# A change to a kernel

A Trainium2 kernel in raw Bass. Each change is traced through the code before it is run; then its result is given, and at the end why.

## The inputs

From the reference program:

~~~python
D_MODEL = 1024
BATCH = 1
SEQ = 512
DEPTH = 2
GRID_W = 64
HEAD_DIM = 64
QBLK = 128
EPS = 1e-6
NEG_INF = -1e30
ROPE_THETA = 10000.0
A_HEADS = 4
A_WIN_R = 8
A_WIN_C = 16
A_COL_BLK = 16
A_KEY_COLS = 32
B_HEADS = 4
B_KV_HEADS = 2
B_WINDOW = 128
T5_BUCKETS = 32
T5_MAX_DIST = 128
C_HEADS = 4
C_KV_HEADS = 2
D_HEADS = 4
D_Q_LORA = 256
D_KV_LORA = 128
D_NOPE = 64
D_ROPE = 32
D_V = 64
N_BRANCH = 4
BRANCH_W = 256
D_FF = ((8 * D_MODEL + 3 * 256 - 1) // (3 * 256)) * 256
A_W = A_HEADS * HEAD_DIM
B_QW = B_HEADS * HEAD_DIM
B_KVW = B_KV_HEADS * HEAD_DIM
C_QW = C_HEADS * HEAD_DIM
C_KVW = C_KV_HEADS * HEAD_DIM
IN_SPLITS = (A_W, A_W, A_W, B_QW, B_KVW, B_KVW, C_QW, C_KVW, C_KVW,
             D_Q_LORA, D_KV_LORA, D_ROPE, N_BRANCH * D_MODEL)
IN_WIDTH = sum(IN_SPLITS)
kernel_name = 'hybrid_gated_encoder_block'
_drawn_inputs = setup_inputs
def setup_inputs(seed: int = 0) -> dict:
    key = jax.random.key(seed)
    ks = jax.random.split(key, 20)
    f32 = jnp.float32
    def nrm(k, shape, scale):
        return jax.random.normal(k, shape, f32) * scale
    def gain(k, shape):
        return 1.0 + 0.05 * jax.random.normal(k, shape, f32)
    return {
        'x': nrm(ks[0], (BATCH, SEQ, D_MODEL), 1.0),
        'w_in': nrm(ks[1], (DEPTH, D_MODEL, IN_WIDTH), D_MODEL ** -0.5),
        'a_rpb': nrm(ks[2], (DEPTH, A_HEADS, 2 * A_WIN_R - 1, 2 * A_WIN_C - 1), 0.5),
        'b_sink': nrm(ks[3], (DEPTH, B_HEADS), 1.0),
        't5_bias': nrm(ks[4], (T5_BUCKETS, B_HEADS), 0.5),
        'c_q_norm': gain(ks[5], (DEPTH, HEAD_DIM)),
        'c_k_norm': gain(ks[6], (DEPTH, HEAD_DIM)),
        'd_q_norm': gain(ks[7], (DEPTH, D_Q_LORA)),
        'd_kv_norm': gain(ks[8], (DEPTH, D_KV_LORA)),
        'd_w_q_up': nrm(ks[9], (DEPTH, D_Q_LORA, D_HEADS * (D_NOPE + D_ROPE)), D_Q_LORA ** -0.5),
        'd_w_kv_up': nrm(ks[10], (DEPTH, D_KV_LORA, D_HEADS * (D_NOPE + D_V)), D_KV_LORA ** -0.5),
        'w_branch': nrm(ks[11], (DEPTH, N_BRANCH, BRANCH_W, D_MODEL), BRANCH_W ** -0.5),
        'w_out': nrm(ks[12], (DEPTH, D_MODEL, D_MODEL), D_MODEL ** -0.5),
        'ln_pre_mix': gain(ks[13], (DEPTH, D_MODEL)),
        'ln_post_mix': gain(ks[14], (DEPTH, D_MODEL)),
        'ln_pre_ffn': gain(ks[15], (DEPTH, D_MODEL)),
        'ln_post_ffn': gain(ks[16], (DEPTH, D_MODEL)),
        'ffn_w_gu': nrm(ks[17], (DEPTH, D_MODEL, 2 * D_FF), D_MODEL ** -0.5),
        'ffn_w_down': nrm(ks[18], (DEPTH, D_FF, D_MODEL), D_FF ** -0.5),
    }
def setup_inputs(seed=0):
    import zlib
    import numpy as np
    out = dict(_drawn_inputs(seed))
    spreads = {}
    factors = {'b_sink': 8.0, 'c_q_norm': 3.47, 'c_k_norm': 3.959, 'd_q_norm': 2.903}
    for name, (base, spread) in spreads.items():
        noise = np.random.default_rng([zlib.crc32(name.encode()), seed]).standard_normal(out[name].shape)
        drawn = base * np.exp(spread * noise) if base else spread * noise
        out[name] = __import__('jax').numpy.asarray(drawn.astype(out[name].dtype))
    for name, factor in factors.items():
        out[name] = (out[name] * factor).astype(out[name].dtype)
    return out
~~~

## The kernel

This version passes the check below. Parts that the changes do not touch are left out, as marked.

~~~python
from contextlib import ExitStack
import numpy as np
import concourse.bass as bass
from concourse import mybir
ALU = mybir.AluOpType
ACT = mybir.ActivationFunctionType
AX = mybir.AxisListType
F32 = mybir.dt.float32
F32R = mybir.dt.float32r
I32 = mybir.dt.int32
P = 128
DM = 1024
KD = DM // P
S = 512
NT = S // P
L = 2
HD = 64
GRID_W, ROWS = 64, 8
DFF = 2816
KF = DFF // P
# ... lines 21 to 27 left out
PIECES = []
# ... lines 29 to 34 left out
N_OUT, N_GU, N_DOWN = 4, KF, 2 * KD
OUT0 = N_FIRST
GU0 = OUT0 + N_OUT
DOWN0 = GU0 + N_GU
PIECES += [(f"out{j}", 2048) for j in range(N_OUT)] + [(f"gu{j}", 2048) for j in range(N_GU)]
PIECES += [(f"down{d}{h}", 1408) for d in range(KD) for h in range(2)]
NP_ = len(PIECES)
PIECE = {name: n for n, (name, _) in enumerate(PIECES)}
KH = KF // 2
# ... lines 44 to 51 left out
DOWNM0 = GUM0 + 2 * KF
# ... lines 53 to 76 left out
SPLIT = [("h", "pre_mix", d) for d in range(KD)]
for _b in BR:
    SPLIT += dict(D=[("latent", c) for c in range(3)] + [("V", "D", t) for t in range(NT)]
# ... lines 80 to 83 left out
    for _h in range(4):
        SPLIT += [("prob", _b, _h, k) for k in range(NT)]
        SPLIT += [("o", _b, _h // 2)] if _h % 2 else []
SPLIT += [("merged", d) for d in range(KD)] + [("h", "pre_ffn", d) for d in range(KD)]
ACT0 = len(SPLIT)
SPLIT += [("act", j) for j in range(KF)]
SPLIT_AT = {n: i for i, n in enumerate(SPLIT)}
N_SPLIT = len(SPLIT)
COPY = [f"Dlat{t}" for t in range(NT)] + [f"Dq{t}" for t in range(NT)] + [f"Dk{t}" for t in range(NT)] + ["Cq0", "Cq1", "Ckv0", "Ckv1"]
COPY_AT = {n: i for i, n in enumerate(COPY)}
N_COPY = len(COPY)
# ... lines 95 to 116 left out
    before, now = GATE_POINTS[b][point:point + 2]
# ... lines 118 to 144 left out
def program(nc, stream, x_in, const_in, params_in, rpb_in, t5_in, hot_in, out):
# ... lines 146 to 188 left out
    act_hi = sb("act_hi", [P, KF, S], F32R, Z)
    act_lo = sb("act_lo", [P, KF, S], F32R, Z + 44 * K)
# ... lines 191 to 226 left out
    with ExitStack() as ctx:
# ... lines 228 to 267 left out
        summed = sem("summed")
        factor_done = sem("factor_done")
        scaled = sem("scaled")
        x_dve = sem("x_dve")
        x_pool = sem("x_pool")
        ffn_tanh = sem("ffn_tanh")
        ffn_scaled = sem("ffn_scaled")
        ffn_gate = sem("ffn_gate")
        ffn_up = sem("ffn_up")
        ffn_full = sem("ffn_full")
        latents = sem("latents")
        c_ready = sem("c_ready")
        v_clear = sem("v_clear")
        chain = sem("chain")
        t5_sem = sem("t5_sem")
        t5_mm = sem("t5_mm")
        t5_copied = sem("t5_copied")
        t5_ready = sem("t5_ready")
        rpb_sem = sem("rpb_sem")
        rpb_in_place = sem("rpb_in_place")
        waited = sem("waited")
        stored = sem("stored")
        def value_place(part, b, t):
            place = part[:, t, :, :].rearrange("p a (c d) -> p a c d", d=HD)[:, :, 0:3:2, :]
            return place if b in "AD" else place[:, 0]
        block = ctx.enter_context(nc.Block())
        @block.sync
        def _(sp):
            def load(l, n, slot, size):
# ... lines 297 to 312 stand in the diff
                if d < FFN_DVE:
                    sp.wait_ge(x_dve, at(L, N_X, X0 + d + 1))
                else:
                    sp.wait_ge(x_pool, at(L, KD, d - FFN_DVE + 1))
                sp.dma_start(out[:, d, :], x[:, d, :]).then_inc(stored, 16)
            sp.wait_ge(stored, 16 * KD)
        @block.gpsimd
        def _(pool):
            pool.sem_inc(piece_split, 2)
            pool.sem_inc(x_pool, X0)
            def split(l, n, slot, size, freed):
                pool.wait_ge(piece_in[slot], l * (8 * NP_) + (n // 2 if isinstance(n, int) else n[1]) * 16 + 16)
                pool.wait_ge(*freed)
                pool.sem_inc(waited, 1)
                pool.tensor_scalar(w_hi[:, slot, 0:size], raw[:, slot, 0:size], 1.0, 0.0, ALU.mult, ALU.add).then_inc(piece_hi, 1)
                m = n if isinstance(n, int) else n[0]
                pool.wait_ge(piece_hi, l * NP_ + m + 1)
                pool.tensor_tensor(w_lo[:, slot, 0:size], raw[:, slot, 0:size], w_hi[:, slot, 0:size].bitcast(F32),
                                   ALU.subtract).then_inc(piece_split, 1)
            ends = dict(Dup=(work_done, "Dkv3"),
                        Aq=(work_done, "Aq1"), Ak=(work_done, "Ak1"), Av=(work_done, "Av1"), Bq=(work_done, "Bq1"),
                        Bkv=(work_done, "Bv"), Cq=(work_done, "Cq1"), Ckv=(work_done, "Ckv1"))
            def free_after(l, n):
                name = PIECES[n][0]
                if name == "Dlat0":
                    return lat_half, at(l, 1, 1)
                if name == "Dlat1":
                    return pv_done, at(l, 9, 1)
                if name in ends:
                    return work_done, at(l, N_WORK, WORK_AT[ends[name][1]] + 1)
                if name.startswith("out"):
                    return main_done, at(l, N_MAIN, WOUT0 + 2 * int(name[3:]) + 2 + 1)
# ... lines 345 to 363 stand in the diff
                    pool.wait_ge(scaled, at(l, 2 * KD, KD + i + 1))
                    pool.tensor_tensor(x[:, d, :], x[:, d, :], kept_h[:, d, :], ALU.add).then_inc(x_pool, 1)
        @block.tensor
        def _(pe):
            pe.sem_inc(main_done, 1)
            pe.wait_ge(t5_loaded, 32)
            pe.matmul(work[0][0:4, :], t5[:, :], hot[:, :], start=True, stop=True).then_inc(t5_mm, 1)
            pe.wait_ge(t5_copied, 1)
            def three(dst, a_hi, a_lo, b_hi, b_lo, first, last, **kw):
                pe.matmul(dst, a_hi, b_hi, start=first, stop=False, **kw)
                pe.matmul(dst, a_hi, b_lo, start=False, stop=False, **kw)
                return pe.matmul(dst, a_lo, b_hi, start=False, stop=last, **kw)
            def wait_piece(l, n):
                pe.wait_ge(piece_split, at(l, NP_, n + 3))
            def wait_split(l, name):
                pe.wait_ge(lo_done, at(l, N_SPLIT, SPLIT_AT[name] + 1))
            def wait_main(l, m):
                if m < 2:
                    return
                kind, b, j = MAIN[m - 2]
                pe.wait_ge(gate_scaled if kind == "gate" else y_used, at(l, 4 * KD, KD * BR.index(b) + j + 1))
            def wait_work(l, w):
                p = w - 3
                if p < 0:
                    return
                n = WORK[p]
                if n[0] == "score":
                    q = 16 * BR.index(n[1]) + 4 * n[2] + n[3]
                    pe.wait_ge(max_done if banded(n[1]) else exp_done, at(l, 64, q + 1))
# ... lines 393 to 396 left out
                elif n in COPY:
# ... lines 398 to 404 left out
            def wait_turn(l, t):
# ... lines 406 to 411 left out
                elif n[1] == "pre_ffn":
                    pe.wait_ge(ffn_up, at(l, KF, KF + 2))
# ... lines 414 to 525 left out
                               pt_lo[:, k % 2, a:z], h % 2 == 0 and k == 0, h % 2 == 1 and k == NT - 1, skip_group_check=True)
                    if h % 2 == 1 and k == NT - 1:
                        mm.then_inc(pv_done, 1)
                turn_prob(0)
                gate_steps(l, b, gate_point(b, h, 4))
                turn_prob(1)
                gate_steps(l, b, gate_point(b, h, 5))
                if h == 2:
                    wait_split(l, ("o", b, 0))
                values(0)
                turn_prob(2)
                gate_steps(l, b, gate_point(b, h, 6))
                values(1)
                turn_prob(3)
                gate_steps(l, b, gate_point(b, h, 7))
                values(2)
                values(3)
                gate_steps(l, b, gate_point(b, h, 8))
            def branch_out(l, b):
                n = PIECE[f"branch{b}"]
                wait_piece(l, n)
                for d in range(KD):
                    m = MAIN_AT[("y", b, d)]
                    wait_main(l, m)
                    for k in range(2):
                        if d == 0:
                            wait_split(l, ("o", b, k))
                        a = DM * k + P * d
# ... lines 554 to 560 stand in the diff
                    if k % 4 == 0:
                        wait_piece(l, PIECE[f"Dlat{k // 4}"])
                    wait_split(l, ("h", "pre_mix", k))
                    a, slot = N_LAT * (k % 4), k // 4
                    for t in range(NT):
                        mm = three((work[t] if t < 3 else pv)[:, 0:N_LAT],
                                   h_hi[:, k, P * t:P * t + P], h_lo[:, k, P * t:P * t + P],
                                   w_hi[:, slot, a:a + N_LAT], w_lo[:, slot, a:a + N_LAT], k == 0, k == KD - 1)
                        if k == KD - 1:
                            mm.then_inc(work_done if t < 3 else pv_done, 1)
                    if k == 3:
                        mm.then_inc(lat_half, 1)
                pe.wait_ge(loaded, 16)
                mean_square(l, "pre_mix")
                gate_steps(l, "D", 0)
                spread(l, "pre_mix")
                gate_steps(l, "D", 1)
                for j in range(3):
                    pe.wait_ge(latents, at(l, 4, 1 if j < 2 else 2))
                    turn_tiles(l, ("latent", j), [d_tm[:, t, P * j:P * j + P] for t in range(NT)])
                gate_steps(l, "D", 2)
                n = PIECE["Dup"]
                wait_piece(l, n)
                for t in range(NT):
                    w = WORK_AT[f"Dq{t}"]
                    wait_work(l, w)
                    for j in range(2):
                        if t == 0:
                            wait_split(l, ("latent", j))
# ... lines 590 to 620 left out
                branch_out(l, "A")
                wait_piece(l, PIECE["Bq"])
                for j in range(2):
                    by_feature(l, f"Bq{j}", PIECE["Bq"], P * j, 256)
                wait_piece(l, PIECE["Bkv"])
                by_feature(l, "Bk", PIECE["Bkv"], 0, 256)
                by_feature(l, "Bv", PIECE["Bkv"], P, 256)
                pe.wait_ge(feature_done, at(l, len(FEATURE), FEATURE.index("Bv") + 1))
                for j in range(2):
                    turn_tiles(l, f"Bv{j}", [feature[:, 3, P * t:P * t + P] for t in (2 * j, 2 * j + 1)])
                for h in range(4):
                    if h == 0:
                        wait_split(l, "Bk")
                    head(l, "B", h)
                branch_out(l, "B")
                wait_piece(l, PIECE["Cq"])
                by_token(l, "Cq0", PIECE["Cq"], (0, 1), 0, 256, 256)
                by_token(l, "Cq1", PIECE["Cq"], (2, 3), 0, 256, 256)
                wait_piece(l, PIECE["Ckv"])
                by_token(l, "Ckv0", PIECE["Ckv"], (0, 1), 0, 256, 256)
                by_token(l, "Ckv1", PIECE["Ckv"], (2, 3), 0, 256, 256)
                gate_steps(l, "C", 0)
                for j in range(3):
                    pe.wait_ge(c_ready, at(l, 2, 1 + j // 2))
                    turn_tiles(l, ("C", j), [c_tm[:, t, P * j:P * j + P] for t in range(NT)])
                    gate_steps(l, "C", 1 + j)
                for h in range(4):
                    if h == 0:
# ... lines 649 to 655 stand in the diff
                            m = 2 * s + j
                            if m < 2:
                                pe.wait_ge(y_used, at(l, 4 * KD, 3 * KD + 6 + m + 1))
                            pe.wait_ge(kept_done, l * 2 * KD + 4 * i + m + 1)
                            for k in range(KD):
                                if m == 0:
                                    wait_split(l, ("merged", k))
                                a = 256 * k + P * j
                                mm = three(main[m % 2][:, :], w_hi[:, s, a:a + P], w_lo[:, s, a:a + P],
                                           h_hi[:, k, :], h_lo[:, k, :], k == 0, k == KD - 1)
                            mm.then_inc(main_done, 1)
                mean_square(l, "post_mix")
                spread(l, "post_mix")
                def gate_up(i, s, js, ks=range(KD), first=False):
                    for j in js if ks[0] == 0 else ():
                        pe.wait_ge(ffn_up if j else ffn_scaled, l * KF + 2 * i + s + 1)
                    for k in ks:
                        if first:
                            wait_split(l, ("h", "pre_ffn", k))
                        for j in js:
                            a = 256 * k + P * j
                            mm = three(ffn_bank[s][j][:, :], w_hi[:, s, a:a + P], w_lo[:, s, a:a + P],
                                       h_hi[:, k, :], h_lo[:, k, :], k == 0, k == KD - 1)
                            if k == KD - 1:
                                mm.then_inc(main_done, 1)
                wait_piece(l, GU0)
                gate_up(0, 0, (0, 1), first=True)
                wait_piece(l, GU0 + 1)
                gate_up(0, 1, (0,), range(2))
                mean_square(l, "pre_ffn")
                gate_up(0, 1, (0,), range(2, KD))
# ... lines 687 to 698 stand in the diff
                        for s in range(2):
                            pe.wait_ge(piece_split, l * NP_ + 4 * i + (DOWN0 + 2 * d + s + 3))
                            for k in range(KH):
                                if d == 0:
                                    wait_split(l, ("act", KH * s + k))
                                kk = KH * s + k
                                mm = three(main[d][:, :], w_hi[:, s, P * k:P * k + P], w_lo[:, s, P * k:P * k + P],
                                           act_hi[:, kk, :], act_lo[:, kk, :], kk == 0, kk == KF - 1)
                            mm.then_inc(main_done if s else down_half, 1)
                mean_square(l, "post_ffn")
# ... lines 709 to 715 stand in the diff
            def wait_turn_done(l, name):
# ... lines 717 to 723 stand in the diff
            def keep(l, name):
                i, sc, kept = NORMS.index(name), scratch_of[name], kept_of[name]
                m0 = WOUT0 if name == "post_mix" else DOWNM0
                for d in range(KD):
                    act.wait_ge(main_done, at(l, N_MAIN, m0 + d + 2))
                    if d >= 2:
                        act.wait_ge(summed, at(l, 4 * KD - 2, (KD if name == "post_mix" else 3 * KD - 1) + d - 1))
                    act.activation(sc["sq"][:, d % 2, :], main[d % 2][:, :], ACT.Square).then_inc(squared, 1)
                    act.activation(kept[:, d, :], main[d % 2][:, :], ACT.Copy, scale=param(name, d)).then_inc(kept_done, 1)
            def mixer_input(l):
                for d in range(KD):
                    act.wait_ge(x_loaded[d // 2], 16)
                    act.wait_ge(x_dve, at(l, N_X, X0 + d + 1 if d < FFN_DVE else N_X))
                    if d >= FFN_DVE:
                        act.wait_ge(x_pool, at(l, KD, d - FFN_DVE + 1))
                    hi(l, ("h", "pre_mix", d), h_hi[:, d, :], x[:, d, :], param("pre_mix", d))
                    act.activation(norm_f["sq"][:, d, :], x[:, d, :], ACT.Square).then_inc(squared, 1)
            def ffn_input(l):
                for d in range(KD):
                    if d < MIX_DVE:
                        act.wait_ge(x_dve, at(l, N_X, N_X + d + 1))
                    else:
                        act.wait_ge(x_pool, at(l, KD, X0 + d - MIX_DVE + 1))
                    hi(l, ("h", "pre_ffn", d), h_hi[:, d, :], x[:, d, :], param("pre_ffn", d))
                    act.activation(norm_f["sq"][:, d, :], x[:, d, :], ACT.Square).then_inc(squared, 1)
            def gate_tanh(l, b, point):
                for of, j in gate_tiles(b, point):
                    act.wait_ge(gate_scaled, at(l, 4 * KD, KD * BR.index(of) + j + 1))
                    act.activation(gates_of[of][:, j, :], gates_of[of][:, j, :], ACT.Tanh, scale=0.5).then_inc(tanh_done, 1)
            def value_parts(l, b, t, src, scale=1.0):
                hi(l, ("V", b, t), value_place(v_hi, b, t), src, scale)
            def head(l, b, h):
                q0 = 16 * BR.index(b) + 4 * h
                for t in range(NT):
                    w = WORK_AT[("score", b, h, t)]
                    n = P * len(window(b, t))
                    src = prob[:, t, 0:n] if banded(b) else work[w % 3][:, 0:n]
                    act.wait_ge(max_done, at(l, 64, q0 + t + 1))
                    e = act.activation(prob[:, t, 0:n], src, ACT.Exp, bias=negmax[:, t:t + 1], accum_out=sums[:, t:t + 1])
                    if b == "B":
                        e = act.activation(esink[:, t:t + 1], param("sink", h), ACT.Exp, bias=negmax[:, t:t + 1])
                    e.then_inc(exp_done, 1)
                    for n in gates_after(b, t):
                        gate_tanh(l, b, gate_point(b, h, n))
                for k in range(NT):
                    qs = [q for q in range(NT) if k in window(b, q)]
                    a, z = P * qs[0], P * (qs[-1] + 1)
                    wait_turn_done(l, ("prob", b, h, k))
                    hi(l, ("prob", b, h, k), pt_hi[:, k % 2, a:z], turn[TURN_AT[("prob", b, h, k)] % 2][:, a:z])
                    gate_tanh(l, b, gate_point(b, h, 4 + k))
                if h % 2:
                    act.wait_ge(pv_done, at(l, 9, 1 + 2 * BR.index(b) + h // 2 + 1))
                    dst, src = o_hi[:, h // 2, :], pv[:, :]
                    if b == "B":
                        dst, src = in_blocks(dst), in_sequence(src)
                    hi(l, ("o", b, h // 2), dst, src)
                gate_tanh(l, b, gate_point(b, h, 8))
# ... lines 781 to 792 stand in the diff
                mixer_input(l)
                act.wait_ge(t5_sem, 16 * l + 16)
                act.dma_start(t5_line, bass.AP(tensor=t5_first.tensor, offset=0, ap=[[0, P], [1, 4 * BIAS_X]])).then_inc(t5_sem, 16)
                act.wait_ge(token_ready, at(l, 1, 1))
                act.wait_ge(pv_done, at(l, 9, 1))
                banks = work + [pv]
                for t in range(NT):
                    r = r_token[:, t:t + 1]
                    act.activation(d_sq[:, t, 0:QL], banks[t][:, 0:QL], ACT.Square, scale=r, accum_out=r_in[:, t:t + 1])
                    e = act.activation(d_sq[:, t, QL:384], banks[t][:, QL:384], ACT.Square, scale=r, accum_out=r_in[:, NT + t:NT + t + 1])
                e.then_inc(lat_squared, 1)
                for t in range(NT):
                    assert next(copies) == f"Dlat{t}"
                    act.activation(d_tm[:, t, :], banks[t][:, 0:N_LAT], ACT.Copy, scale=r_token[:, t:t + 1]).then_inc(copied, 1)
                act.wait_ge(t5_sem, 16 * l + 32)
                act.dma_start(bias_b[:, :, :], bass.AP(tensor=t5_line.tensor, offset=P - 1,
                                                       ap=[[4 * BIAS_X - 1, P], [BIAS_X, 4], [1, 384]])).then_inc(t5_ready, 16)
                for j in range(3):
                    wait_turn_done(l, ("latent", j))
                    hi(l, ("latent", j), lat_hi[:, j, :], turn[TURN_AT[("latent", j)] % 2][:, :], param("latent", j))
                for t in range(NT):
                    wait_work_done(l, f"Dq{t}")
                    copy(l, f"Dq{t}", dq_tm[:, t, :], work[WORK_AT[f"Dq{t}"] % 3][:, 0:384])
                act.wait_ge(v_clear, at(l, 2, 2))
                for t in range(NT):
                    wait_work_done(l, f"Dkv{t}")
                    kv = work[WORK_AT[f"Dkv{t}"] % 3][:, :].rearrange("p (h c) -> p h c", h=4)
                    copy(l, f"Dk{t}", dk_tm[:, t, :].rearrange("p (h c) -> p h c", h=4)[:, :, 0:HD], kv[:, :, 0:HD])
                    value_parts(l, "D", t, view(kv[:, :, HD:P], [[2 * P, 2], [P, 2], [1, HD]]))
# ... lines 822 to 858 left out
                for h in range(4):
                    head(l, "B", h)
                def copy_tiles(name, cols, at_col):
                    wait_work_done(l, name)
                    assert next(copies) == name
                    for t in (2 * int(name[-1]), 2 * int(name[-1]) + 1):
                        e = act.activation(c_tm[:, t, at_col:at_col + cols], work[WORK_AT[name] % 3][:, 256 * (t % 2):256 * (t % 2) + cols],
                                           ACT.Copy, scale=r_token[:, t:t + 1])
                    e.then_inc(copied, 1)
                copy_tiles("Cq0", 256, 0)
                copy_tiles("Cq1", 256, 0)
                for j in range(2):
                    copy_tiles(f"Ckv{j}", P, 256)
                    for t in (2 * j, 2 * j + 1):
                        src = work[WORK_AT[f"Ckv{j}"] % 3][:, 256 * (t % 2) + P:256 * (t % 2) + 2 * P]
                        value_parts(l, "C", t, src.rearrange("p (c d) -> p c d", d=HD), r_token[:, t:t + 1])
                for j in range(3):
                    wait_turn_done(l, ("C", j))
                    src = turn[TURN_AT[("C", j)] % 2][:, :]
                    if j < 2:
                        hi(l, ("C", j), qa_hi[:, j, :], src, HD ** -0.5)
                    else:
                        hi(l, ("C", j), ka_hi[:, 0, :], src)
                for j in range(4):
                    gate_tanh(l, "C", j)
                for h in range(4):
                    head(l, "C", h)
                for d in range(KD):
                    act.wait_ge(merged_done, at(l, 3 * KD, 2 * KD + d + 1))
# ... lines 888 to 894 stand in the diff
                        act.wait_ge(ffn_full, l * KF + 2 * i + s + 1)
                        act.sem_inc(waited, 1)
                        act.activation(act_hi[:, bass.ds(2 * i + s, 1), :].rearrange("p a s -> p (a s)"), ffn_g[:, s, :],
                                       ACT.Copy).then_inc(hi_done, 1)
                keep(l, "post_ffn")
        @block.vector
        def _(dve):
            dve.sem_inc(ffn_scaled, 2)
            dve.sem_inc(ffn_up, 2)
            dve.sem_inc(x_dve, X0 + KD)
            dve.wait_ge(t5_mm, 1)
            dve.tensor_copy(t5_row[:, :], work[0][0:4, :]).then_inc(t5_copied, 1)
            steps = [0]
            def step(l, ins):
# ... lines 909 to 915 stand in the diff
                if scale is None:
                    dve.tensor_tensor(dst, src, part.bitcast(F32), ALU.subtract).then_inc(lo_done, 1)
                else:
                    dve.scalar_tensor_tensor(out=dst, in0=src, scalar=scale, in1=part.bitcast(F32),
                                             op0=ALU.mult, op1=ALU.subtract).then_inc(lo_done, 1)
            def feature_tile(l, name, in_order=False):
                n = FEATURE.index(name)
                dve.wait_ge(work_done, at(l, N_WORK, WORK_AT[name] + 1))
                dst, src, factors = feature[:, n % 4, :], work[WORK_AT[name] % 3][:, :], r_all[:, :]
                if in_order:
                    dst, src, factors = in_sequence(dst), in_blocks(src), in_blocks(factors)
                dve.tensor_tensor(dst, src, factors, ALU.mult).then_inc(feature_done, 1)
            def gate_scale(l, b, point):
                for of, j in gate_tiles(b, point):
                    if j == 0 and of in BR[2:]:
                        dve.wait_ge(y_used, at(l, 4 * KD, KD * BR.index(of)))
                    m = MAIN_AT[("gate", of, j)]
                    dve.wait_ge(main_done, at(l, N_MAIN, m + 2))
                    dve.tensor_tensor(gates_of[of][:, j, :], main[m % 2][:, :], r_all[:, :], ALU.mult).then_inc(gate_scaled, 1)
            def root(l, n, last=None):
                v, y, t = r_in[:, 0:n], r_out[:, 0:n], r_tmp[:, 0:n]
                step(l, dve.tensor_scalar(y.bitcast(I32), v.bitcast(I32), -0.5, float(0x5F3759DF), ALU.mult, ALU.add))
                for i in range(3):
                    step(l, dve.tensor_tensor(t, y, y, ALU.mult))
                    step(l, dve.scalar_tensor_tensor(out=t, in0=t, scalar=-0.5, in1=v, op0=ALU.mult, op1=ALU.mult))
                    e = dve.scalar_tensor_tensor(out=y, in0=t, scalar=1.5, in1=y, op0=ALU.add, op1=ALU.mult)
                    if i == 2 and last is not None:
                        e.then_inc(last, 1)
# ... lines 944 to 1051 left out
                        gate_scale(l, b, gate_point(b, h, n))
                for k in range(NT):
                    qs = [q for q in range(NT) if k in window(b, q)]
                    a, z = P * qs[0], P * (qs[-1] + 1)
                    lo(l, ("prob", b, h, k), pt_lo[:, k % 2, a:z], turn[TURN_AT[("prob", b, h, k)] % 2][:, a:z], pt_hi[:, k % 2, a:z])
                    gate_scale(l, b, gate_point(b, h, 4 + k))
                if h % 2:
                    j = h // 2
                    dst, src, part = o_lo[:, j, :], pv[:, :], o_hi[:, j, :]
                    if b == "B":
                        dst, src, part = in_blocks(dst), in_sequence(src), in_blocks(part)
                    lo(l, ("o", b, j), dst, src, part)
                gate_scale(l, b, gate_point(b, h, 8))
            def gate_outputs(l, b):
                def merged_lo(d):
                    lo(l, ("merged", d), h_lo[:, d, :], merged[:, d, :], h_hi[:, d, :], 0.5)
                for d in range(KD):
                    m = MAIN_AT[("y", b, d)]
                    dve.wait_ge(main_done, at(l, N_MAIN, m + 2))
                    dve.wait_ge(tanh_done, at(l, 4 * KD, KD * BR.index(b) + d + 1))
                    dst = merged[:, d, :] if b == BR[0] else yt[:, d % 2, :]
                    if b != BR[0] and d >= 2:
                        dve.wait_ge(merged_done, at(l, 3 * KD, KD * (BR.index(b) - 1) + d - 1))
                    dve.scalar_tensor_tensor(out=dst, in0=gates_of[b][:, d, :], scalar=1.0, in1=main[m % 2][:, :],
                                             op0=ALU.add, op1=ALU.mult).then_inc(y_used, 1)
                    if b != BR[0]:
                        dve.wait_ge(y_used, at(l, 4 * KD, KD * BR.index(b) + d + 1))
                        dve.tensor_tensor(merged[:, d, :], merged[:, d, :], yt[:, d % 2, :], ALU.add).then_inc(merged_done, 1)
                    if b == BR[-1] and d >= KD - AHEAD:
# ... lines 1081 to 1087 stand in the diff
                dve.wait_ge(lat_squared, at(l, 1, 1))
                dve.wait_ge(turn_done, at(l, N_TURN, TURN_AT[("spread", "pre_mix")] + 1))
                dve.tensor_scalar(r_in[:, 0:NT], r_in[:, 0:NT], 1.0 / QL, EPS, ALU.mult, ALU.add)
                step(l, dve.tensor_scalar(r_in[:, NT:2 * NT], r_in[:, NT:2 * NT], 1.0 / KVL, EPS, ALU.mult, ALU.add))
                root(l, 2 * NT)
                dve.tensor_copy(r_all[:, :], factor(l, "pre_mix")).then_inc(mix_factor, 1)
                dve.wait_ge(copied, at(l, N_COPY, COPY_AT["Dlat3"] + 1))
                for i, (lo_c, hi_c) in enumerate(((0, QL), (QL, QL + KVL))):
                    dve.tensor_tensor(d_tm[:, :, lo_c:hi_c], d_tm[:, :, lo_c:hi_c],
                                      view(r_out[:, NT * i:], [[1, NT], [0, hi_c - lo_c]]), ALU.mult).then_inc(latents, 1)
                cos, sin = (c(n).rearrange("p (t c) -> p t c", t=NT) for n in ("cosD", "sinD"))
                k1, k2 = d_tm[:, :, 384:400], d_tm[:, :, 400:416]
                kr = [rope_d[:, i, 0:64].rearrange("p (t c) -> p t c", t=NT) for i in range(4)]
                for i, (a1, a2) in enumerate(((k1, cos), (k2, sin), (k2, cos), (k1, sin))):
                    e = dve.tensor_tensor(kr[i], a1, a2, ALU.mult)
                step(l, e)
                k_out = dk_tm[:, :, :].rearrange("p t (h c) -> p t h c", h=4)
                wide = [view(rope_d[:, i, 0:64], [[16, NT], [0, 4], [1, 16]]) for i in range(4)]
                dve.tensor_tensor(k_out[:, :, :, 64:80], wide[0], wide[1], ALU.subtract)
                dve.tensor_tensor(k_out[:, :, :, 80:96], wide[2], wide[3], ALU.add).then_inc(latents, 1)
                for j in range(3):
                    lo(l, ("latent", j), lat_lo[:, j, :], turn[TURN_AT[("latent", j)] % 2][:, :], lat_hi[:, j, :], param("latent", j))
                dve.wait_ge(mix_factor, at(l, 1, 1))
                gate_scale(l, "D", 0)
                gate_scale(l, "D", 1)
                gate_scale(l, "D", 2)
                for part in (v_hi, v_lo):
                    dve.memset(part[:, :, :, HD:2 * HD].rearrange("p a b c -> p (a b) c").bitcast(F32), 0.0).then_inc(v_clear, 1)
                for t in range(NT):
# ... lines 1117 to 1143 left out
                for t in range(NT):
                    assert next(splits) == ("V", "A", t)
# ... lines 1146 to 1168 left out
                dve.wait_ge(copied, at(l, N_COPY, COPY_AT["Cq1"] + 1))
                norm_and_rotate(l, 0, 4, "cq")
                for t in range(NT):
                    src = work[WORK_AT[f"Ckv{t // 2}"] % 3][:, 256 * (t % 2) + P:256 * (t % 2) + 2 * P]
                    value_parts(l, "C", t, src.rearrange("p (c d) -> p c d", d=HD), r_token[:, t:t + 1])
                dve.wait_ge(copied, at(l, N_COPY, COPY_AT["Ckv1"] + 1))
                dve.wait_ge(c_ready, at(l, 2, 1))
                norm_and_rotate(l, 4, 2, "ck")
                gate_scale(l, "C", 0)
                for j in range(3):
                    src = turn[TURN_AT[("C", j)] % 2][:, :]
                    if j < 2:
                        lo(l, ("C", j), qa_lo[:, j, :], src, qa_hi[:, j, :], HD ** -0.5)
                    else:
                        lo(l, ("C", j), ka_lo[:, 0, :], src, ka_hi[:, 0, :])
                for j in range(1, 4):
                    gate_scale(l, "C", j)
                for h in range(4):
                    head(l, "C", h)
                gate_outputs(l, "C")
                output_factor(l, "post_mix")
                for d in range(KD + LAG):
                    if d < KD:
                        add_output(l, "post_mix", d, d, d < MIX_DVE)
                    if d >= LAG:
                        e = d - LAG
                        lo(l, ("h", "pre_ffn", e), h_lo[:, e, :], x[:, e, :], h_hi[:, e, :], param("pre_ffn", e))
                sum_squares(l, "pre_ffn", KD)
# ... lines 1197 to 1203 stand in the diff
                        dve.wait_ge(main_done, l * N_MAIN + 4 * i + (GUM0 + 2 * s + 2))
                        dve.wait_ge(lo_done, l * N_SPLIT + 2 * i + (ACT0 + s - 1))
                        dve.tensor_tensor(ffn_g[:, s, :], gate_bank[:, :], r_ffn[:, :], ALU.mult).then_inc(ffn_scaled, 1)
                        dve.wait_ge(ffn_tanh, n + 1)
                        dve.scalar_tensor_tensor(out=ffn_g[:, s, :], in0=ffn_t[:, s, :], scalar=1.0, in1=ffn_g[:, s, :],
                                                 op0=ALU.add, op1=ALU.mult).then_inc(ffn_gate, 1)
                        dve.wait_ge(ffn_gate, n + 1)
                        dve.wait_ge(main_done, l * N_MAIN + 4 * i + (GUM0 + 2 * s + 3))
                        dve.tensor_tensor(ffn_t[:, s, :], up_bank[:, :], r_ffn[:, :], ALU.mult).then_inc(ffn_up, 1)
                        dve.wait_ge(ffn_up, n + 3)
                        dve.scalar_tensor_tensor(out=ffn_g[:, s, :], in0=ffn_g[:, s, :], scalar=0.5, in1=ffn_t[:, s, :],
                                                 op0=ALU.mult, op1=ALU.mult).then_inc(ffn_full, 1)
                        dve.wait_ge(hi_done, l * N_SPLIT + 2 * i + (ACT0 + s + 1))
                        j = bass.ds(2 * i + s, 1)
                        dve.tensor_tensor(act_lo[:, j, :].rearrange("p a s -> p (a s)"), ffn_g[:, s, :],
                                          act_hi[:, j, :].rearrange("p a s -> p (a s)").bitcast(F32), ALU.subtract).then_inc(lo_done, 1)
                output_factor(l, "post_ffn")
                for i, d in enumerate([*range(FFN_DVE, KD), *range(FFN_DVE)]):
                    add_output(l, "post_ffn", d, i, d < FFN_DVE)
                dve.wait_ge(x_dve, at(l, N_X, N_X + MIX_DVE + FFN_DVE))
                dve.sem_inc(x_dve, X0)
                dve.sem_inc(chain, N_CHAIN - steps[0])
def weight_stream(w_in, w_q, w_kv, w_branch, w_out, w_gu, w_down):
    def piece(w):
        k, n = w.shape
        return w.reshape(k // P, P, n).transpose(1, 0, 2).reshape(P, -1)
    def order(heads):
        return heads.reshape(4, HD, -1)[[0, 2, 1, 3]].reshape(4 * HD, -1)
    stream = np.zeros((L, NP_, P, 2048), np.float32)
    for l in range(L):
# ... lines 1234 to 1295 left out
def kernel(x, w_in, a_rpb, b_sink, t5_bias, c_q_norm, c_k_norm, d_q_norm, d_kv_norm, d_w_q_up, d_w_kv_up,
# ... lines 1297 to 1305 left out
    params = np.zeros((L, P, N_PARAM), np.float32)
    def put(name, l, a):
        params[l, :, PARAMS[name][0]:PARAMS[name][1]] = a
    for l in range(L):
# ... lines 1310 to 1315 left out
    rpb = np.zeros((L, N_RPB), np.float32)
    rpb[:, :4 * RPB_HEAD].reshape(L, 4, 15, RPB_ROW)[:, :, :, 16:47] = a_rpb
# ... lines 1318 to 1331 left out
~~~

## The check

Each version is built for the chip and then run in the instruction-level simulator with its race detector on. The run must end, and the outputs must be finite and agree with the reference within bounds. A version can fail by a data race, a semaphore race, a deadlock, NaN or inf, wrong values, a read of memory that it has not written, or a refusal by the build. The simulator fills memory that was never written with NaN and refuses most reads of bytes that still belong to an earlier tile.

## Change 1, to the kernel above

~~~diff
--- before.py
+++ after.py
@@ -297,16 +297,16 @@
                 sp.wait_ge(piece_split, l * NP_ + n + 1)
                 src = stream[bass.ds(l * NP_ + n, 1), :, 0:size].rearrange("a p c -> (a p) c")
                 sp.dma_start(raw[:, slot, 0:size], src).then_inc(piece_in[slot], 16)
-            with sp.Fori(0, L) as l:
+            for l in range(L):
                 for n in range(4):
                     load(l, n, n % 2, PIECES[n][1])
                     if n == 0:
                         sp.wait_ge(kept_done, at(l, 2 * KD, 2))
                         sp.dma_start(params[:, :], params_in[bass.ds(l, 1), :, :].rearrange("a p c -> (a p) c")).then_inc(params_in_place, 16)
-                with sp.Fori(2, DOWN0 // 2) as i:
+                for i in range(2, DOWN0 // 2):
                     for s in range(2):
                         load(l, 2 * i + s, s, 2048)
-                with sp.Fori(DOWN0 // 2, NP_ // 2) as i:
+                for i in range(DOWN0 // 2, NP_ // 2):
                     for s in range(2):
                         load(l, 2 * i + s, s, KH * P)
             for d in [*range(FFN_DVE - 1), *range(FFN_DVE, KD), FFN_DVE - 1]:
@@ -345,19 +345,19 @@
                 if name.startswith("gate"):
                     return main_done, at(l, N_MAIN, MAIN_AT[("gate", name[4], 2 * int(name[5]) + 1)] + 2)
                 return main_done, at(l, N_MAIN, MAIN_AT[("y", name[6], KD - 1)] + 2)
-            with pool.Fori(0, L) as l:
+            for l in range(L):
                 split(l, 0, 0, PIECES[0][1], (main_done, at(l, N_MAIN, 1)))
                 for n in range(1, GU0 + 2):
                     split(l, n, n % 2, PIECES[n][1], free_after(l, n - 2) if n >= 2 else (main_done, at(l, N_MAIN, 1)))
                 for d in range(MIX_DVE, KD):
                     pool.wait_ge(scaled, at(l, 2 * KD, d + 1))
                     pool.tensor_tensor(x[:, d, :], x[:, d, :], kept_m[:, d, :], ALU.add).then_inc(x_pool, 1)
-                with pool.Fori(GU0 // 2 + 1, DOWN0 // 2) as i:
+                for i in range(GU0 // 2 + 1, DOWN0 // 2):
                     for s in range(2):
                         split(l, (2 * i + s, i), s, 2048, (main_done, at(l, N_MAIN, (2 * i + s - OUT0) * 2 + WOUT0 - 2 + 1)))
                 for n in (DOWN0, DOWN0 + 1):
                     split(l, n, n % 2, KH * P, (main_done, at(l, N_MAIN, (n - OUT0) * 2 + WOUT0 - 2 + 1)))
-                with pool.Fori(DOWN0 // 2 + 1, NP_ // 2) as i:
+                for i in range(DOWN0 // 2 + 1, NP_ // 2):
                     split(l, (2 * i, i), 0, KH * P, (down_half, l * KD + i - DOWN0 // 2))
                     split(l, (2 * i + 1, i), 1, KH * P, (main_done, at(l, N_MAIN, DOWNM0 + i - DOWN0 // 2 + 1)))
                 for i, d in enumerate(range(FFN_DVE, KD)):
@@ -554,7 +554,7 @@
                         mm = three(main[m % 2][:, :], w_hi[:, n % 2, a:a + P], w_lo[:, n % 2, a:a + P],
                                    o_hi[:, k, :], o_lo[:, k, :], k == 0, k == 1)
                     mm.then_inc(main_done, 1)
-            with pe.Fori(0, L) as l:
+            for l in range(L):
                 for t in range(3):
                     wait_work(l, WORK_AT[f"Dlat{t}"])
                 for k in range(KD):
@@ -649,7 +649,7 @@
                         wait_split(l, ("C", 2))
                     head(l, "C", h)
                 branch_out(l, "C")
-                with pe.Fori(0, 2) as i:
+                for i in range(2):
                     for s in range(2):
                         pe.wait_ge(piece_split, l * NP_ + 2 * i + (OUT0 + s + 3))
                         for j in range(2):
@@ -687,12 +687,12 @@
                 gate_up(0, 1, (1,), range(1))
                 spread(l, "pre_ffn")
                 gate_up(0, 1, (1,), range(1, KD))
-                with pe.Fori(1, KF // 2) as i:
+                for i in range(1, KF // 2):
                     for s in range(2):
                         pe.wait_ge(piece_split, l * NP_ + 2 * i + (GU0 + s + 3))
                         gate_up(i, s, (0,))
                         gate_up(i, s, (1,))
-                with pe.Fori(0, KD // 2) as i:
+                for i in range(KD // 2):
                     for d in range(2):
                         pe.wait_ge(ffn_up if d else ffn_scaled, at(l, KF, KF + 2))
                         pe.wait_ge(kept_done, l * 2 * KD + 2 * i + KD + d + 1)
@@ -709,7 +709,7 @@
                 spread(l, "post_ffn")
         @block.scalar
         def _(act):
-            splits = iter(SPLIT)
+            splits = iter(SPLIT[:ACT0] * L)
             def hi(l, name, dst, src, scale=1.0):
                 assert next(splits) == name
                 act.activation(dst, src, ACT.Copy, scale=scale).then_inc(hi_done, 1)
@@ -717,7 +717,7 @@
                 act.wait_ge(turn_done, at(l, N_TURN, TURN_AT[name] + 1))
             def wait_work_done(l, name):
                 act.wait_ge(work_done, at(l, N_WORK, WORK_AT[name] + 1))
-            copies = iter(COPY)
+            copies = iter(COPY * L)
             def copy(l, name, dst, src):
                 assert next(copies) == name
                 act.activation(dst, src, ACT.Copy).then_inc(copied, 1)
@@ -781,12 +781,12 @@
             act.sem_inc(kept_done, 2)
             act.dma_start(hot[:, :], hot_in).then_inc(t5_loaded, 16)
             act.dma_start(t5[:, :], t5_in).then_inc(t5_loaded, 16)
-            for d in range(0, KD, 2):
+            for d in range(KD, 2):
                 act.dma_start(x[:, d:d + 2, :], x_in[:, d:d + 2, :]).then_inc(x_loaded[d // 2], 16)
             act.dma_start(const[:, :], const_in).then_inc(loaded, 16)
             act.wait_ge(t5_copied, 1)
             act.dma_start(t5_first, t5_row[:, :]).then_inc(t5_sem, 16)
-            with act.Fori(0, L) as l:
+            for l in range(L):
                 line = rpb_in[bass.ds(l, 1), :]
                 act.dma_start(rpb_line, bass.AP(tensor=line.tensor, offset=line.offset, ap=[[0, 16], [1, N_RPB]])).then_inc(rpb_sem, 16)
                 act.wait_ge(params_in_place, 16 * l + 16)
@@ -888,7 +888,7 @@
                     hi(l, ("merged", d), h_hi[:, d, :], merged[:, d, :], 0.5)
                 keep(l, "post_mix")
                 ffn_input(l)
-                with act.Fori(0, KF // 2) as i:
+                for i in range(KF // 2):
                     for s in range(2):
                         act.wait_ge(ffn_scaled, l * KF + 2 * i + s + 3)
                         act.activation(ffn_t[:, s, :], ffn_g[:, s, :], ACT.Tanh, scale=0.5).then_inc(ffn_tanh, 1)
@@ -909,7 +909,7 @@
                 ins.then_inc(chain, 1)
                 steps[0] += 1
                 dve.wait_ge(chain, at(l, N_CHAIN, steps[0]))
-            splits = iter(SPLIT)
+            splits = iter(SPLIT[:ACT0] * L)
             def lo(l, name, dst, src, part, scale=None, after=None):
                 assert next(splits) == name
                 dve.wait_ge(hi_done, at(l, N_SPLIT, SPLIT_AT[after or name] + 1))
@@ -1081,7 +1081,8 @@
                         merged_lo(d - (KD - AHEAD))
                 for d in range(AHEAD, KD) if b == BR[-1] else ():
                     merged_lo(d)
-            with dve.Fori(0, L) as l:
+            for l in range(L):
+                steps[0] = 0
                 dve.wait_ge(params_in_place, 16 * l + 16)
                 mixer_input(l)
                 dve.wait_ge(loaded, 16)
@@ -1197,7 +1198,7 @@
                 token_factor(l, "pre_ffn")
                 step(l, dve.tensor_copy(r_ffn[:, :], factor(l, "pre_ffn")))
                 dve.sem_inc(waited, 1)
-                with dve.Fori(0, KF // 2) as i:
+                for i in range(KF // 2):
                     for s in range(2):
                         n = l * KF + 2 * i + s
                         gate_bank, up_bank = ffn_bank[s]
~~~

### Trace

1. Hunks in order.
 - Sync: `Fori(0, L)`, `Fori(2, DOWN0 // 2)` and `Fori(DOWN0 // 2, NP_ // 2)` become Python loops; they touch `raw`, `params`, `piece_in`, `piece_split`, `params_in_place`.
 - Pool: the layer loop and the two piece loops become Python; they touch `w_hi`, `w_lo`, `piece_hi`, `piece_split`.
 - Tensor: the layer loop, the out loop of 2 trips, the gate/up loop from 1 to 11 and the down loop of 4 trips; they touch `main`, `ffn_bank`, `main_done`, `down_half`.
 - Scalar: `splits` becomes `iter(SPLIT[:ACT0] * L)` and `copies` becomes `iter(COPY * L)`. The x loading loop changes from `range(0, KD, 2)` to `range(KD, 2)`. The layer loop and the FFN loop become Python.
 - Vector: `splits` is repeated likewise, `steps[0] = 0` opens each layer, and the layer and FFN loops become Python.

2. Sync loops. Are the trips the same? `l` takes 0 and 1, as in `Fori(0, L)` with L = 2. `load` has `sp.wait_ge(piece_split, l * NP_ + n + 1)` and `src = stream[bass.ds(l * NP_ + n, 1), ...]`. At l = 0, n = 0 the wait asks for 1, and `pool.sem_inc(piece_split, 2)` meets it. At l = 1, n = 0 it asks for NP_ + 1, which is 2 plus the first NP_ − 1 splits. A constant index in `bass.ds` names the same row as a register index. With KF = 22, `N_OUT + N_GU + 2 * KD` is 4 + 22 + 16 = 42 pieces after `OUT0`. Pieces 0 to 3 come from the first loop, and `2 * i + s` from i = 2 upward covers the rest. Closed.

3. Pool loops. Does the tuple form of `n` survive? `split(l, (2 * i + s, i), ...)` takes `n[1]` = i for `piece_in`, giving `l * (8 * NP_) + 16 * i + 16`. For n = 2i + s the other form gives `(n // 2) * 16 + 16`, the same number. `m = n[0]` gives `piece_hi >= l * NP_ + m + 1`. Every value is now an integer. In the down loop at i = DOWN0 // 2 + 1 the slot 0 wait is `down_half >= l * KD + 1`, and the last trip asks for KD − 1 = 7 more than `l * KD`. The later `for i, d in enumerate(...)` rebinds `i` after its last use in the piece loops. Closed.

4. Tensor loops. The out loop has i = 0, 1 with `m = 2 * s + j` from 0 to 3, so `kept_done >= l * 16 + 4 * i + m + 1` goes from 1 to 8 in layer 0. ACT starts it at 2 and `keep` adds 8 per norm, so the wait for tile 2 (value 3) follows the first copy out of `main[0]`. The gate/up loop still begins at 1, since `gate_up(0, ...)` is done by hand; `ffn_up if j else ffn_scaled` is asked for `2 * i + s + 1`, so 3 at i = 1, s = 0, and 22 at i = 10, s = 1. The down loop takes `KD // 2` = 4 trips of two tiles. Addresses `main[d]`, `w_hi[:, s, ...]` do not depend on `i`. Closed.

5. Scalar iterators. With Fori the body was traced once, so one pass over the list was enough. With two traced passes the list must be repeated. Do the act entries upset it? `ACT0 = len(SPLIT)` is taken before `("act", j)` is appended, and those tiles are made by a direct `act.activation(act_hi[:, bass.ds(2 * i + s, 1), :]...)` and not through `hi`. So `hi` consumes ACT0 names per layer, and `SPLIT[:ACT0] * L` begins again at `("h", "pre_mix", 0)`. `COPY * L` does the same for `copies`, whose names are consumed in full each layer. `lo` on Vector does not name the act tiles either; its list is right too. Closed.

6. Vector counter. `step` waits for `at(l, N_CHAIN, steps[0])`, with `steps[0]` counting increments within a layer. The layer ends with `dve.sem_inc(chain, N_CHAIN - steps[0])`, filling up to N_CHAIN. Without a reset layer 1 would count on; `steps[0] = 0` brings it to 1 again, and the wait goes to N_CHAIN + 1. Do any steps before the layer loop get lost? The printed prologue only makes `sem_inc` calls, a wait on `t5_mm` and a `tensor_copy` to `t5_row`. Closed.

7. FFN loops on Scalar and Vector. At l = 0, i = 0, s = 0 ACT waits `ffn_scaled >= 3`: the initial 2 plus one. Vector waits `ffn_tanh >= n + 1` = 1, then `ffn_gate` 1, `ffn_up` 3. ACT waits `ffn_full >= 1`; Vector then waits `hi_done >= ACT0 + 1`. At the last trip, i = 10, s = 1, these read 24, 22, 22, 24, 22 and ACT0 + 22. The handshake is the one of the rolled loop. Closed.

8. The x loading loop. What does `for d in range(KD, 2):` give? `KD = DM // P` = 1024 // 128 = 8, so it is `range(8, 2)`: start 8, stop 2, default step 1. This is empty. The body `act.dma_start(x[:, d:d + 2, :], x_in[:, d:d + 2, :]).then_inc(x_loaded[d // 2], 16)` is issued zero times, where the earlier form issued it at d = 0, 2, 4, 6 for `x_loaded[0..3]`.

9. Who waits for it? ACT goes on through `const`, `t5_copied`, the `t5_first` DMA, the `rpb_line` DMA and `params_in_place >= 16`. The last is met: SP loads piece 0 (`piece_split` is 2, asked 1), then waits `kept_done` for 2, which `act.sem_inc(kept_done, 2)` gives. PE's t5 matmul gets `t5_loaded` = 32 from ACT's two DMAs, and Vector's copy raises `t5_copied`. So ACT reaches `mixer_input(0)`, whose first line is `act.wait_ge(x_loaded[d // 2], 16)` with d = 0. `x_loaded[0]` stays 0: no other printed line increments it, and SP's printed body loads only `raw` and `params`.

10. Does another engine fail sooner on x? Vector's `lo` begins with `dve.wait_ge(hi_done, ...)`, and the first `hi_done` is due from `hi(l, ("h", "pre_mix", 0), ...)` behind ACT's blocked wait. Vector's own `mixer_input` stands in lines left out. PE waits in `wait_split(l, ("h", "pre_mix", 0))` on `lo_done`. Pool reads x only after `scaled`; it splits the first pieces, then blocks at `free_after`, which for piece 0 is `lat_half`, a PE increment. SP blocks when slots are not freed, and its stores of x come after both layers. The printed reads of x all stand behind the missing increment, so no uninitialised value is consumed by them.

11. The unrolling is consistent in every printed place. The empty `range(KD, 2)` removes the only printed producer of `x_loaded`, and ACT's first wait on it can never be met on any schedule. PE, Vector, Pool and SP then wait on each other behind ACT. The forecast is a hang in layer 0, before any wrong number can leave the chip.

Verdict before the run: it deadlocks (chance of passing: 2 in 100).

### Result

The version deadlocked.

~~~text
DeadlockException: Deadlock detected!
simulate(): machine quiescent with 49 timeline(s) still parked — deadlock:
  core 0 I-10773: parked on SemWait { wait: SyncWait { sync_type: semaphore, id: 102, ant_name: Some("x_loaded0"), wait_mode: sem_ge_imm, wait_value: Some(16), wait_reg: None }, receive_overhead_ns: 4 }
  core 0 I-120: parked on SemWait { wait: SyncWait { sync_type: semaphore, id: 109, ant_name: Some("piece_split"), wait_mode: sem_ge_imm, wait_value: Some(5), wait_reg: None }, receive_overhead_ns: 0 }
  core 0 I-12217: parked on SemWait { wait: SyncWait { sync_type: semaphore, id: 115, ant_name: Some("hi_done"), wait_mode: sem_ge_imm, wait_value: Some(1), wait_reg: None }, receive_overhead_ns: 7 }
[cut]
~~~

## Trying a fix

Steps 8 and 9 found this fault: the empty `range(KD, 2)` issues no load of `x`, so the wait for 16 on `x_loaded0` stays parked, and `hi_done` at 1 and `piece_split` at 5 wait behind it. The repair must supply the four loads at d = 0, 2, 4, 6.

~~~diff
--- before.py
+++ after.py
@@ -782,5 +782,5 @@
             act.dma_start(hot[:, :], hot_in).then_inc(t5_loaded, 16)
             act.dma_start(t5[:, :], t5_in).then_inc(t5_loaded, 16)
-            for d in range(KD, 2):
+            for d in range(0, KD, 2):
                 act.dma_start(x[:, d:d + 2, :], x_in[:, d:d + 2, :]).then_inc(x_loaded[d // 2], 16)
             act.dma_start(const[:, :], const_in).then_inc(loaded, 16)
~~~

With `range(0, KD, 2)` each of `x_loaded[0]` to `x_loaded[3]` receives 16 again, so ACT passes its first wait and `hi_done` can rise. The trips and counts of the unrolled loops match the rolled ones in the printed places. The remaining risk is a fault that the early hang hid: an iterator or counter in left-out lines traced once before, or a limit on the much longer instruction streams. No printed line points to either. Chance of passing: 85 in 100.

The patched version passed the check.

The run confirms that the four loads at d = 0, 2, 4, 6 release the wait and that the unrolled version then ends with values within bounds. It tests the other hunks only together, and the patched version was not run on a chip. The patch cures the fault: it puts back the missing increments, adds no order, and keeps every unrolled loop. That `piece_split` waits behind the loads rests partly on left-out lines.

## Why change 1 failed

The rule is in the code: a `wait_ge` ends only when enough increments arrive, and the only printed increment of `x_loaded` is in the body of the loop that loads `x`. Before the change the explicit start 0 gave that body its trips.

A chip would hang as well (not run): the Trainium skill's page on debugging hangs lists unsatisfiable semaphore waits as a cause.

The trace in hindsight. The verdict before the run was right. Step 8 decided it with `range(8, 2)`, and step 9 named the exact wait in the message.

Step 7 lists for the last trip "24, 22, 22, 24, 22 and ACT0 + 22". In layer 0, `ffn_scaled` is 20 + 1 + 3 = 24, `ffn_tanh` and `ffn_gate` are n + 1 = 22, `ffn_up` is n + 3 = 24, `ffn_full` is 22 and `hi_done` is ACT0 + 22, so the list holds.

Steps 9 and 10 rested partly on left-out lines, for other uses of `x_loaded` and for Vector's `mixer_input`. The message settles the first for the check, since `x_loaded0` never reached 16. The patched version keeps the repeated iterators and the reset of `steps[0]`, and its pass agrees with steps 5 and 6.

To carry over. When a change touches the bounds of a loop, also of one that was a Python loop before, evaluate the new range with its constants, and where trips are lost list the waits that depend on the increments in its body.
